# Hybrid conv, SSM and mixture-of-experts trunk: the Vector engine's per-job step count in the expert loop, and the scratch placement of the final norm

A Trainium2 kernel in raw Bass, reviewed for correctness before it was run.

## The reference

~~~python
import math
import jax, jax.numpy as jnp
from jax import lax
import numpy as np
D_MODEL = 2048
BATCH = 1
SEQ = 256
DEPTH = 1
CHUNK = 64
MIX_WIDTH = D_MODEL
CONV_CH = MIX_WIDTH // 2
SSM_CH = MIX_WIDTH - CONV_CH
CONV_WIDTH = 31
SSM_GROUP_WIDTH = 16
SSM_GROUPS = SSM_CH // SSM_GROUP_WIDTH
SSM_STATE = 64
IN_COLS = 2 * CONV_CH + 2 * SSM_CH
N_GROUPS = 4
EXPERTS_PER_GROUP = 8
TOP_K = 2
D_EXPERT = 512
EPS = 1e-6
kernel_name = 'hymba_conformer_s5_hmoe_trunk'
def rms_norm(x, g):
    xf = x.astype(jnp.float32)
    y = xf * lax.rsqrt(jnp.mean(xf * xf, axis=-1, keepdims=True) + EPS)
    return (y * g.astype(jnp.float32)).astype(x.dtype)
def layer_norm(x, g, b):
    xf = x.astype(jnp.float32)
    mu = jnp.mean(xf, axis=-1, keepdims=True)
    var = jnp.mean(jnp.square(xf - mu), axis=-1, keepdims=True)
    y = (xf - mu) * lax.rsqrt(var + EPS)
    return (y * g.astype(jnp.float32) + b.astype(jnp.float32)).astype(x.dtype)
def modulate(h, shift, scale):
    return h * (1.0 + scale[:, None, :]) + shift[:, None, :]
def conformer_conv(val, gate, dw_w, dw_b, ln_g, ln_b):
    z = val * jax.nn.sigmoid(gate)
    z = lax.conv_general_dilated(
        z, dw_w[:, None, :].astype(z.dtype), window_strides=(1,),
        padding=[(CONV_WIDTH - 1, 0)],
        dimension_numbers=('NWC', 'WIO', 'NWC'),
        feature_group_count=CONV_CH) + dw_b
    z = layer_norm(z, ln_g, ln_b)
    return jax.nn.silu(z)
def s5_ssm(u, gate, a_re, a_im, b_re, b_im, c_re, c_im, d_skip, log_dt):
    dtype = u.dtype
    bsz, seq, _ = u.shape
    f32 = jnp.float32
    uf = u.astype(f32).reshape(bsz, seq, SSM_GROUPS, SSM_GROUP_WIDTH)
    dt = jnp.exp(log_dt.astype(f32))[:, None]
    lr, li = a_re.astype(f32), a_im.astype(f32)
    mag = jnp.exp(lr * dt)
    ang = li * dt
    abar_re, abar_im = mag * jnp.cos(ang), mag * jnp.sin(ang)
    den = lr * lr + li * li
    nr, ni = abar_re - 1.0, abar_im
    f_re = (nr * lr + ni * li) / den
    f_im = (ni * lr - nr * li) / den
    br, bi = b_re.astype(f32), b_im.astype(f32)
    bb_re = f_re[..., None] * br - f_im[..., None] * bi
    bb_im = f_re[..., None] * bi + f_im[..., None] * br
    bu_re = jnp.einsum('blgh,gph->blgp', uf, bb_re)
    bu_im = jnp.einsum('blgh,gph->blgp', uf, bb_im)
    a_seq_re = jnp.broadcast_to(abar_re, (1, seq, SSM_GROUPS, SSM_STATE))
    a_seq_im = jnp.broadcast_to(abar_im, (1, seq, SSM_GROUPS, SSM_STATE))
    def combine(e1, e2):
        a1r, a1i, b1r, b1i = e1
        a2r, a2i, b2r, b2i = e2
        ar = a1r * a2r - a1i * a2i
        ai = a1r * a2i + a1i * a2r
        brr = a2r * b1r - a2i * b1i + b2r
        bii = a2r * b1i + a2i * b1r + b2i
        return (ar, ai, brr, bii)
    _, _, s_re, s_im = lax.associative_scan(combine, (a_seq_re, a_seq_im, bu_re, bu_im), axis=1)
    y = (jnp.einsum('blgp,ghp->blgh', s_re, c_re.astype(f32))
         - jnp.einsum('blgp,ghp->blgh', s_im, c_im.astype(f32)))
    y = y + uf * d_skip.astype(f32).reshape(SSM_GROUPS, SSM_GROUP_WIDTH)
    y = y.reshape(bsz, seq, SSM_CH)
    return (jax.nn.gelu(y) * jax.nn.sigmoid(gate.astype(f32))).astype(dtype)
def hier_moe(h, rg_w, rg_b, re_w, re_b, w_gate, w_up, w_down):
    bsz, seq, d = h.shape
    f32 = jnp.float32
    t = h.reshape(bsz * seq, d)
    g_logits = (t @ rg_w + rg_b).astype(f32)
    g_prob = jax.nn.softmax(g_logits, axis=-1)
    g_idx = jnp.argmax(g_logits, axis=-1)
    g_w = jnp.take_along_axis(g_prob, g_idx[:, None], axis=-1)
    e_logits = (jnp.einsum('td,gde->tge', t, re_w) + re_b).astype(f32)
    e_sel = jnp.take_along_axis(e_logits, g_idx[:, None, None], axis=1)[:, 0]
    top_v, top_i = lax.top_k(e_sel, TOP_K)
    top_w = jax.nn.softmax(top_v, axis=-1) * g_w
    e_w = jnp.sum(jax.nn.one_hot(top_i, EXPERTS_PER_GROUP, dtype=f32) * top_w[..., None], axis=1)
    comb = (jax.nn.one_hot(g_idx, N_GROUPS, dtype=f32)[:, :, None] * e_w[:, None, :]).astype(t.dtype)
    y = jnp.zeros_like(t)
    for g in range(N_GROUPS):
        a = jnp.einsum('td,edf->tef', t, w_gate[g])
        u = jnp.einsum('td,edf->tef', t, w_up[g])
        hm = jax.nn.silu(a) * u * comb[:, g, :, None]
        y = y + jnp.einsum('tef,efd->td', hm, w_down[g])
    return y.reshape(bsz, seq, d)
def setup_inputs(seed: int = 0) -> dict:
    key = jax.random.key(seed)
    ks = jax.random.split(key, 32)
    f32 = jnp.float32
    L, D = DEPTH, D_MODEL
    nrm = lambda k, shape, s: jax.random.normal(k, shape, f32) * s
    gain = lambda k, shape: 1.0 + 0.02 * jax.random.normal(k, shape, f32)
    n_idx = jnp.arange(SSM_STATE, dtype=f32)
    a_re = -0.5 + 0.01 * jax.random.normal(ks[10], (L, SSM_GROUPS, SSM_STATE), f32)
    a_im = math.pi * n_idx + 0.01 * jax.random.normal(ks[11], (L, SSM_GROUPS, SSM_STATE), f32)
    log_dt = jax.random.uniform(ks[18], (L, SSM_GROUPS), f32, math.log(1e-3), math.log(1e-1))
    return {
        'x': jax.random.normal(ks[0], (BATCH, SEQ, D), f32),
        'c': jax.random.normal(ks[1], (BATCH, D), f32),
        'w_ada': nrm(ks[2], (L, D, 6 * D), 0.5 * D ** -0.5),
        'b_ada': nrm(ks[3], (L, 6 * D), 0.02),
        'norm1_g': gain(ks[4], (L, D)),
        'w_in': nrm(ks[5], (L, D, IN_COLS), D ** -0.5),
        'conv_w': nrm(ks[6], (L, CONV_WIDTH, CONV_CH), CONV_WIDTH ** -0.5),
        'conv_b': nrm(ks[7], (L, CONV_CH), 0.02),
        'conv_ln_g': gain(ks[8], (L, CONV_CH)),
        'conv_ln_b': nrm(ks[9], (L, CONV_CH), 0.02),
        'ssm_a_re': a_re,
        'ssm_a_im': a_im,
        'ssm_b_re': nrm(ks[12], (L, SSM_GROUPS, SSM_STATE, SSM_GROUP_WIDTH), (2 * SSM_GROUP_WIDTH) ** -0.5),
        'ssm_b_im': nrm(ks[13], (L, SSM_GROUPS, SSM_STATE, SSM_GROUP_WIDTH), (2 * SSM_GROUP_WIDTH) ** -0.5),
        'ssm_c_re': nrm(ks[14], (L, SSM_GROUPS, SSM_GROUP_WIDTH, SSM_STATE), (2 * SSM_STATE) ** -0.5),
        'ssm_c_im': nrm(ks[15], (L, SSM_GROUPS, SSM_GROUP_WIDTH, SSM_STATE), (2 * SSM_STATE) ** -0.5),
        'ssm_d': nrm(ks[16], (L, SSM_CH), 1.0),
        'ssm_log_dt': log_dt,
        'out_norm_conv_g': gain(ks[17], (L, CONV_CH)),
        'out_norm_ssm_g': gain(ks[19], (L, SSM_CH)),
        'w_out': nrm(ks[20], (L, MIX_WIDTH, D), MIX_WIDTH ** -0.5),
        'norm2_g': gain(ks[21], (L, D)),
        'router_group_w': nrm(ks[22], (L, D, N_GROUPS), D ** -0.5),
        'router_group_b': nrm(ks[23], (L, N_GROUPS), 0.01),
        'router_expert_w': nrm(ks[24], (L, N_GROUPS, D, EXPERTS_PER_GROUP), D ** -0.5),
        'router_expert_b': nrm(ks[25], (L, N_GROUPS, EXPERTS_PER_GROUP), 0.01),
        'exp_w_gate': nrm(ks[26], (L, N_GROUPS, EXPERTS_PER_GROUP, D, D_EXPERT), D ** -0.5),
        'exp_w_up': nrm(ks[27], (L, N_GROUPS, EXPERTS_PER_GROUP, D, D_EXPERT), D ** -0.5),
        'exp_w_down': nrm(ks[28], (L, N_GROUPS, EXPERTS_PER_GROUP, D_EXPERT, D), D_EXPERT ** -0.5),
        'final_norm_g': gain(ks[29], (D,)),
    }
def reference(x, c, w_ada, b_ada, norm1_g, w_in, conv_w, conv_b, conv_ln_g, conv_ln_b,
              ssm_a_re, ssm_a_im, ssm_b_re, ssm_b_im, ssm_c_re, ssm_c_im, ssm_d, ssm_log_dt,
              out_norm_conv_g, out_norm_ssm_g, w_out, norm2_g,
              router_group_w, router_group_b, router_expert_w, router_expert_b,
              exp_w_gate, exp_w_up, exp_w_down, final_norm_g):
    c_act = jax.nn.silu(c)
    for l in range(DEPTH):
        mod = c_act @ w_ada[l] + b_ada[l]
        shift1, scale1, gate1, shift2, scale2, gate2 = jnp.split(mod, 6, axis=-1)
        h = modulate(rms_norm(x, norm1_g[l]), shift1, scale1)
        p = h @ w_in[l]
        o = 0
        conv_val = p[..., o:o + CONV_CH]; o += CONV_CH
        conv_gate = p[..., o:o + CONV_CH]; o += CONV_CH
        ssm_in = p[..., o:o + SSM_CH]; o += SSM_CH
        ssm_gate = p[..., o:o + SSM_CH]
        y_conv = conformer_conv(conv_val, conv_gate, conv_w[l], conv_b[l], conv_ln_g[l], conv_ln_b[l])
        y_ssm = s5_ssm(ssm_in, ssm_gate, ssm_a_re[l], ssm_a_im[l], ssm_b_re[l], ssm_b_im[l],
                       ssm_c_re[l], ssm_c_im[l], ssm_d[l], ssm_log_dt[l])
        y = jnp.concatenate([rms_norm(y_conv, out_norm_conv_g[l]),
                             rms_norm(y_ssm, out_norm_ssm_g[l])], axis=-1) @ w_out[l]
        x = x + gate1[:, None, :] * y
        h = modulate(rms_norm(x, norm2_g[l]), shift2, scale2)
        y = hier_moe(h, router_group_w[l], router_group_b[l], router_expert_w[l], router_expert_b[l],
                     exp_w_gate[l], exp_w_up[l], exp_w_down[l])
        x = x + gate2[:, None, :] * y
    return rms_norm(x, final_norm_g)
_drawn_inputs = setup_inputs
def setup_inputs(seed=0):
    import zlib
    import numpy as np
    out = dict(_drawn_inputs(seed))
    spreads = {}
    factors = {'norm1_g': 4.998,
     'conv_b': 4.071,
     'conv_ln_g': 5.516,
     'conv_ln_b': 8.0,
     'ssm_a_re': 64.0,
     'ssm_a_im': 3.22,
     'ssm_b_re': 16.407,
     'ssm_b_im': 24.891,
     'ssm_c_re': 4.102,
     'ssm_c_im': 3.747,
     'ssm_log_dt': 3.367,
     'out_norm_conv_g': 6.849,
     'out_norm_ssm_g': 5.464,
     'norm2_g': 3.822,
     'router_group_b': 7.467,
     'router_expert_b': 6.633,
     'final_norm_g': 8.095}
    for name, (base, spread) in spreads.items():
        noise = np.random.default_rng([zlib.crc32(name.encode()), seed]).standard_normal(out[name].shape)
        drawn = base * np.exp(spread * noise) if base else spread * noise
        out[name] = __import__('jax').numpy.asarray(drawn.astype(out[name].dtype))
    for name, factor in factors.items():
        out[name] = (out[name] * factor).astype(out[name].dtype)
    return out
~~~

## The kernel before

This version deadlocked:

~~~text
DeadlockException: Deadlock detected!
simulate(): machine quiescent with 23 timeline(s) still parked — deadlock:
  core 0 I-2686: parked on DeviceAcquire { device: Engine { engine: PE, component: WAIT_STAGE }, role: OTHER, parts: DeviceParts { mask: 65535, mode: 0 } }
  core 0 I-2686: parked on SemWait { wait: SyncWait { sync_type: semaphore, id: 205, ant_name: Some("picks_ready"), wait_mode: sem_ge_reg, wait_value: None, wait_reg: Some("PE_tmp_2683") }, receive_overhead_ns: 29 }
  core 0 I-2687: parked on DeviceAcquire { device: Engine { engine: PE, component: WAIT_STAGE }, role: OTHER, parts: DeviceParts { mask: 65535, mode: 0 } }
  core 0 I-2688: parked on DeviceAcquire { device: Engine { engine: PE, component: WAIT_STAGE }, role: OTHER, parts: DeviceParts { mask: 65535, mode: 0 } }
  core 0 I-2689: parked on DeviceAcquire { device: Engine { engine: PE, component: WAIT_STAGE }, role: OTHER, parts: DeviceParts { mask: 65535, mode: 0 } }
  core 0 I-3862: parked on SemWait { wait: SyncWait { sync_type: semaphore, id: 206, ant_name: Some("tokens_gathered"), wait_mode: sem_ge_reg, wait_value: None, wait_reg: Some("Activation_tmp_3859") }, receive_overhead_ns: 8 }
  core 0 I-3864: parked on DeviceAcquire { device: Engine { engine: Activation, component: WAIT_STAGE }, role: OTHER, parts: DeviceParts { mask: 65535, mode: 0 } }
[cut]
~~~

Parts that the change does not touch are left out, as marked.

~~~python
import math
from contextlib import ExitStack
import concourse.bass as bass
from concourse import mybir
ALU = mybir.AluOpType
ACT = mybir.ActivationFunctionType
AX = mybir.AxisListType
F32 = mybir.dt.float32
I32 = mybir.dt.int32
U32 = mybir.dt.uint32
P = 128
D = 2048
T = 256
TT = T // P
KD = D // P
CH = 1024
CT_ = CH // P
TAPS = 31
PAD = TAPS - 1
G, HG, S = 64, 16, 64
PAIRS = G // 2
QUADS = PAIRS // 4
HALF = T // 2
NG, NE, F = 4, 8, 512
EXP = NG * NE
SLOTS = 64
BE = 4
NB = EXP // BE
JOBS = (T // SLOTS) * NB
N = 512
EPS = 1e-6
MAGIC = 1.5 * 2.0 ** 23
TWO_PI_DOWN = 6.283185
PI_DOWN = 3.1415925
# ... lines 35 to 37 left out
RING = 12
UNIT = 2048
A_UNITS, B_UNITS, C_UNITS, D_UNITS = 32, 96, 16, 48
B_ORDER = [8, 9, 10, 11, 0, 1, 2, 3, 4, 5, 6, 7]
def ring_use(n):
    if n < A_UNITS:
        return n % 8, n // 8
    r, s = divmod(n - A_UNITS, RING)
    s = B_ORDER[s]
    return s, r + (4 if s < 8 else 0)
D_BASE = A_UNITS + B_UNITS + C_UNITS
D_USES = [13 if s < 8 else 10 for s in range(RING)]
CHUNKS = [(2048, "u"), (2560, "u"), (1024, "gate"), (0, "value"), (1536, "gate"), (512, "value"),
          (3072, "out_gate"), (3584, "out_gate")]
TURNED = {0: 0, 1: 4, 3: 0, 5: 4, 6: 0, 7: 4}
ADA_PARTS = [2, 3, 4, 5]
def side_jobs(g):
    jobs = []
    chunk, j = g // 4 - 1, g % 4
    if chunk in TURNED:
        jobs.append(("turn", chunk, j))
    if g >= 5 and (g - 5) % 2 == 0 and (g - 5) // 2 < QUADS:
        jobs.append(("drive", (g - 5) // 2))
    if g >= 8 and (g - 8) % 2 == 0 and (g - 8) // 2 < QUADS:
        jobs.append(("read", (g - 8) // 2))
    return jobs
SIDE = [j for g in range(36) for j in side_jobs(g) if j[0] != "drive"]
def side_number(job):
    return SIDE.index(job)
def trunk(nc, a, out):
    ctx = ExitStack()
    with ctx:
        def sb(name, shape, dt=F32):
            return ctx.enter_context(nc.sbuf_tensor(name, shape, dt))
        def sem(name):
            return ctx.enter_context(nc.semaphore(name))
        ring = sb("ring", [P, RING, UNIT])
        KB = 256
        arena = sb("arena", [P, 122 * KB])
        def at(kb, words, parts=P):
            o = int(kb * KB)
            return arena[0:parts, o:o + words]
        hT = at(0, 16 * KB).rearrange("p (k t) -> p k t", k=KD)
        cosT = at(16, 16 * KB).rearrange("p (q t) -> p q t", q=PAIRS)
        sinT = at(32, 16 * KB).rearrange("p (q t) -> p q t", q=PAIRS)
        uT = at(48, 8 * KB).rearrange("p (c t) -> p c t", c=CT_)
        zT = at(56, CT_ * (PAD + T)).rearrange("p (c t) -> p c t", c=CT_)
        rot = at(66, 32 * KB).rearrange("p (b w r t) -> p b w r t", b=2, w=2, r=4)
        driveT = at(98, 8 * KB).rearrange("p (c q s) -> p c q s", c=2, q=QUADS)
        readT = at(106, 8 * KB).rearrange("p (c q s) -> p c q s", c=2, q=QUADS)
        rows = at(114, 8 * KB).rearrange("p (b t n) -> p b t n", b=2, t=TT)
        sgT = at(98, 8 * KB).rearrange("p (c t) -> p c t", c=CT_)
        xr = at(66, 16 * KB).rearrange("p (t d) -> p t d", t=TT)
        bst = at(82, 16 * KB, 32).rearrange("p (c s) -> p c s", c=2)
        cst = at(48, 4 * KB).rearrange("p (c q s) -> p c q s", c=2, q=QUADS)
        cexp = at(52, 8 * KB).rearrange("p (c q g s) -> p c q g s", c=2, q=QUADS, g=2)
        cwst = at(60, 4 * KB, TAPS + 1)
        vst = at(64, P, 40)
        prm = at(98, 20 * P, 32).rearrange("p (n s) -> p n s", n=20)
        btmp = at(108, 4 * KB).rearrange("p (n f) -> p n f", n=2)
        bdiag = at(114, 8 * KB).rearrange("p (c r g h) -> p c r g h", c=2, r=PAIRS, g=2)
        conv = at(16, 8 * KB).rearrange("p (c t) -> p c t", c=CT_)
        sq = at(24, 8 * KB).rearrange("p (c t) -> p c t", c=CT_)
        stat = at(40, 4 * T).rearrange("p (n t) -> p n t", n=4)
        x1 = at(66, 16 * KB).rearrange("p (t d) -> p t d", t=TT)
        gate1 = at(82, 8 * KB)
        gtmp = at(90, 4 * KB).rearrange("p (b n) -> p b n", b=2)
        xn = at(0, 16 * KB).rearrange("p (t d) -> p t d", t=TT)
        xT = at(16, 16 * KB).rearrange("p (k t) -> p k t", k=KD)
        acc = at(32, 16 * KB).rearrange("p (t d) -> p t d", t=TT)
        yexp = at(48, 8 * KB).rearrange("p (n c) -> p n c", n=4)
        silu = at(56, 2 * KB)
        hid = at(58, 2 * KB)
        hidT = at(60, 2 * KB).rearrange("p (j s) -> p j s", j=4)
        pick = at(62, 2 * KB).rearrange("p (t s) -> p t s", t=TT)
        wpick = at(64, 2 * KB).rearrange("p (t s) -> p t s", t=TT)
        wpickT = at(90, 2 * KB).rearrange("p (r t) -> p r t", r=2)
        gate2 = at(98, 8 * KB)
        fgain = at(106, 8 * KB)
        junk = at(114, 8 * KB)
        ident = sb("ident", [P, P])
        iota = sb("iota", [P, SLOTS])
        ccol = sb("ccol", [P, KD])
        g1 = sb("g1", [P, KD])
        g2 = sb("g2", [P, KD])
        mod = sb("mod", [P, 6, KD])
        modrow = sb("modrow", [P, N])
        ss = sb("ss", [P, 8])
        rstd = sb("rstd", [P, 4])
        ldt = sb("ldt", [32, 2])
        dt = sb("dt", [32, 2])
        decay = sb("decay", [P, PAIRS])
        rot128 = sb("rot128", [P, 2, PAIRS])
        carry = sb("carry", [P, 3, 4, 2])
        vT = sb("vT", [P, 5, CT_])
        skip = sb("skip", [P, P])
        rbias = sb("rbias", [NG + EXP, 1])
        halfpi = sb("halfpi", [P, 1])
        eps = sb("eps", [P, 1])
        odd = sb("odd", [P, 2])
        cwT = at(65, 256).rearrange("p (c t) -> p c t", c=CT_)
        bada = at(64.5, 6 * KD).rearrange("p (m k) -> p m k", m=6)
        par = at(112, 4 * PAIRS).rearrange("p (n q) -> p n q", n=4)
        iota_i = at(112.5, P).bitcast(I32)
        steps = at(113, HALF)
        part_i = at(113.5, 1).bitcast(I32)
        place = [int(94 * KB)]
        def small(shape, dt_=F32, parts=P):
            words = math.prod(shape)
            v = arena[0:parts, place[0]:place[0] + words]
            place[0] += words
            if dt_ != F32:
                v = v.bitcast(dt_)
            if len(shape) == 2:
                v = v.rearrange("p (a b) -> p a b", a=shape[0])
            if len(shape) == 3:
                v = v.rearrange("p (a b c) -> p a b c", a=shape[0], b=shape[1])
            return v
        before = small([P])
        ones = small([P])
        mean_w = small([P])
        lgT = small([T], parts=NG + EXP)
        sel = small([TT, 3, EXP])
        comb = small([TT, EXP])
        assert place[0] <= 98 * KB
        place = [int(92 * KB)]
        lg = small([TT, NG + EXP])
        gp = small([TT, 8])
        top = small([TT, 8])
        topi = small([TT, 8], U32)
        etop = small([TT, 8])
        etopi = small([TT, 8], U32)
        rt = small([TT, 16])
        rank = small([TT, EXP])
        rankc = small([TT, BE])
        counts = small([EXP])
        assert place[0] <= 94 * KB
        bada2 = at(45, 6 * KD).rearrange("p (m k) -> p m k", m=6)
        wr = at(114, KD * (NG + EXP)).rearrange("p (k e) -> p k e", k=KD)
        wrg = at(117, KD * NG).rearrange("p (k g) -> p k g", k=KD)
        wre = at(118, NG * KD * NE).rearrange("p (g k e) -> p g k e", g=NG, k=KD)
        jm = at(118, JOBS * JOBS).rearrange("p (j x) -> p j x", j=JOBS)
        jb = at(114, 6 * JOBS).rearrange("p (j x) -> p j x", j=6)
        jobtab = at(116, 2 * JOBS).rearrange("p (j x) -> p j x", j=2)
        jobi = at(116.5, JOBS, 1).bitcast(I32)
        jobn = at(117, 1, 1).bitcast(I32)
        ps = ctx.enter_context(nc.psum_tensor("ps", [P, 8, N], F32))
        mod_dram = nc.dram_tensor("mod_scratch", [6, D], F32, kind="Internal").ap()
        gate_dram = nc.dram_tensor("gate_scratch", [2, D], F32, kind="Internal").ap()
        landed = [sem(f"unit_landed_{s}") for s in range(RING)]
        consumed = sem("units_consumed")
        x_landed = sem("x_landed")
        c_landed = sem("c_landed")
        setup_landed = sem("setup_landed")
        bada_landed = sem("ada_bias_landed")
# ... lines 193 to 317 left out
        C_ORDER = [(n, q) for n in range(3) for q in (2, 3)] + [(n, q) for n in range(3) for q in (0, 1)] \
            + [(3, q) for q in (2, 3, 0, 1)]
        OUT_BANKS = [(0, 1), (4, 5), (2, 3), (0, 1)]
        block = ctx.enter_context(nc.Block())
        @block.sync
        def _(sp):
# ... lines 324 to 335 left out
            for m in range(B_UNITS):
# ... lines 337 to 339 left out
                if kind == "in":
                    c0 = CHUNKS[i][0]
                    start(n, s, ring[:, s, :].rearrange("p (k n) -> p k n", k=4),
                          w_in[:, 4 * k:4 * k + 4, c0:c0 + N])
                else:
                    c0 = ADA_PARTS[i] * D
                    start(n, s, ring[:, s, :], w_ada[k, :, c0:c0 + D])
# ... lines 347 to 354 left out
            def job_units(j, e0):
                m = 0
                for pr in range(2):
                    for stage in range(3):
                        for u in range(4):
                            for x in range(2):
# ... lines 361 to 363 left out
                                if stage < 2:
                                    w = (w_gate, w_up)[stage]
                                    src = w[bass.ds(e, 1), :, u * UNIT:(u + 1) * UNIT].rearrange("e p n -> (e p) n")
                                    dst = ring[:, s, :]
                                else:
                                    src = w_down[bass.ds(e, 1), :, :, u * N:(u + 1) * N].rearrange("e p j n -> (e p) j n")
                                    dst = ring[:, s, :].rearrange("p (j n) -> p j n", j=4)
# ... lines 371 to 385 left out
        def _(pe):
# ... lines 387 to 429 left out
            for b in range(8):
                for q in range(4):
                    c, qq = (b % 4) // 2, (b % 2) * 4 + q
                    if b < 4:
                        src = bdiag[:, c, :, :, :].rearrange("p r g h -> p (r g h)")[:, qq * P:(qq + 1) * P]
                    else:
                        src = cexp[:, c, qq, :, :].rearrange("p g s -> p (g s)")
                    if b >= 4:
# ... lines 438 to 440 left out
            def side(g):
                for job in side_jobs(g):
# ... lines 443 to 457 left out
                    if job[0] == "turn":
# ... lines 459 to 462 left out
                        for t in range(TT):
                            last = tr(ps[:, 3, t * P:(t + 1) * P], rows[:, i % 2, t, j * P:(j + 1) * P], P)
                    else:
                        q = job[1]
                        pe.wait_ge(states_ready, q + 1)
                        pe.wait_ge(skip_ready, q + 1)
                        b = q % 2
                        mm(ps[:, 3, 0:T], skip[:, :], uT[:, q, :], start=True, stop=False, skip_group_check=True)
                        for c, w, x in ((0, 0, 0), (0, 1, 1), (1, 0, 1), (1, 1, 0)):
                            for r in range(4):
                                last = mm(ps[32 * r:32 * r + 32, 3, 0:T], readT[:, c, q, 32 * r:32 * r + 32],
                                          rot[:, b, w, r, x * T:(x + 1) * T], start=False,
                                          stop=(c == 1 and w == 1), skip_group_check=True)
                    last.then_inc(side_done, 1)
            for it in range(8):
                for u in range(4):
                    for kind in range(3):
                        n = A_UNITS + it * RING + 3 * u + kind
                        s, use = ring_use(n)
                        if kind == 0:
# ... lines 483 to 495 left out
                            last.then_inc(consumed, 1)
                        else:
                            m = it * 8 + 2 * u + kind - 1
                            if m % KD == 0:
# ... lines 500 to 514 left out
            def out_units(ms):
                for m in ms:
                    c, q = C_ORDER[m]
                    s, use = ring_use(A_UNITS + B_UNITS + m)
                    pe.wait_ge(landed[s], 16 * (use + 1))
                    src, k0 = (uT, 4 * q - 8) if q >= 2 else (conv, 4 * q)
                    if m == 0:
                        pe.wait_ge(rows_ready, 16)
# ... lines 523 to 572 left out
            mm(ps[:, 2, 0:EXP], before, sel[:, 0, 2, :], start=True, stop=True)
            mm(ps[:, 2, EXP:2 * EXP], before, sel[:, 1, 2, :], start=True, stop=False)
            mm(ps[:, 2, EXP:2 * EXP], ones, sel[:, 0, 2, :], start=False, stop=True)
            mm(ps[:, 2, 2 * EXP:3 * EXP], ones, sel[:, 0, 2, :], start=True, stop=False)
            mm(ps[:, 2, 2 * EXP:3 * EXP], ones, sel[:, 1, 2, :], start=False, stop=True).then_inc(rank_done, 1)
            def job(j):
                pe.wait_ge(picks_ready, j + 1)
# ... lines 580 to 593 left out
                for pr in range(2):
                    for stage in range(3):
# ... lines 596 to 601 left out
                        def combine(n):
# ... lines 603 to 605 left out
                            for t in range(TT):
                                if n or pr:
                                    pe.wait_ge(added, j * 16 + pr * 8 + 2 * n + t - 1)
                                mm(ps[:, 6 + t, :], wpickT[:, pr, t * P:(t + 1) * P], yexp[:, n, :],
                                   start=True, stop=True).then_inc(combined, 1)
                        for u in range(4):
                            for x in range(2):
# ... lines 613 to 615 left out
                                for kk in range(4):
                                    if stage < 2:
                                        k = 4 * u + kk
                                        slot = (2 * pr + x) * SLOTS
                                        last = mm(ps[half, stage, :], xT[:, k, slot:slot + SLOTS],
                                                  ring[:, s, kk * N:(kk + 1) * N], start=(k == 0),
                                                  stop=(k == KD - 1), skip_group_check=True)
                                    else:
                                        last = mm(ps[half, 2 + u % 2, :], hidT[:, kk, half],
                                                  ring[:, s, kk * N:(kk + 1) * N], start=(kk == 0),
# ... lines 626 to 632 left out
                        if stage < 2:
                            pe.drain().then_inc((gate_done, up_done)[stage], 1)
                        else:
                            combine(3)
            with pe.Fori(0, NB) as j:
# ... lines 638 to 644 left out
        def _(act):
            A = nc.scalar.activation
# ... lines 647 to 719 left out
            for b in range(8):
                c, q = (b % 4) // 2, (b % 2) * 4
                act.wait_ge(bc_turned, b + 1)
                dst = (driveT if b < 4 else readT)[:, c, q:q + 4, :].rearrange("p q s -> p (q s)")
                nc.scalar.copy(dst, ps[:, 4 + b % 4, :]).then_inc(bc_stored, 1)
            act.wait_ge(pads_ready, 1)
            def side(g):
                for job in side_jobs(g):
# ... lines 728 to 731 left out
                    if job[0] == "turn":
# ... lines 733 to 736 left out
                        nc.scalar.copy(dst, ps[:, 3, 0:T]).then_inc(side_stored, 1)
                    else:
                        A(uT[:, job[1], :], ps[:, 3, 0:T], ACT.Gelu_apprx_tanh).then_inc(side_stored, 1)
            for it in range(8):
# ... lines 741 to 748 left out
                for t in range(TT):
                    f = ACT.Sigmoid if kind in ("gate", "out_gate") else ACT.Copy
                    A(rows[:, it % 2, t, :], ps[:, t, :], f).then_inc(rows_ready, 1)
                if it % 2:
# ... lines 753 to 825 left out
            for t in range(TT):
                act.wait_ge(fin_sq_in, t + 1)
                if t:
                    act.wait_ge(fin_sq, t)
                A(junk, x1[:, t, :], ACT.Square, accum_out=ss[:, t:t + 1]).then_inc(fin_sq, 1)
                act.wait_ge(fin_var, t + 1)
                A(rstd[:, 2 + t:3 + t], rstd[:, t:t + 1], ACT.Sqrt).then_inc(fin_root, 1)
        @block.gpsimd
        def _(pool):
# ... lines 835 to 848 left out
            def diagonal(q):
                if q:
                    pool.wait_ge(side_done, side_number(("read", q - 1)) + 1)
                gp_.tensor_scalar(skip[:, :], ident[:, :], vT[:, 4, q:q + 1], None, ALU.mult).then_inc(skip_ready, 1)
            pool.wait_ge(cw_stored, 1)
            for q in range(QUADS):
# ... lines 855 to 876 left out
            for r in range(rounds):
                rb = slice(r * NB, (r + 1) * NB)
                if r:
                    link(gp_.tensor_scalar(over, counts, float(r * SLOTS), None, ALU.is_gt))
                    link(gp_.tensor_tensor(jm[:, 1, 0:16], over[:, 0:EXP:2], over[:, 1:EXP:2], ALU.add))
                    link(gp_.tensor_tensor(flag[:, rb], jm[:, 1, 0:16:2], jm[:, 1, 1:16:2], ALU.add))
                    link(gp_.tensor_scalar(flag[:, rb], flag[:, rb], 1.0, None, ALU.min))
                link(gp_.tensor_scalar(e0[:, rb], iota[:, 0:NB], float(BE), None, ALU.mult))
                link(gp_.memset(r0[:, rb], float(r * SLOTS)))
            link(gp_.memset(jm, 1.0))
# ... lines 887 to 900 left out
            for i, val in enumerate((e0, r0)):
                link(gp_.tensor_tensor(jm, pos.unsqueeze(1).to_broadcast([P, JOBS, JOBS]),
                                       iota[:, 0:JOBS].unsqueeze(2).to_broadcast([P, JOBS, JOBS]), ALU.subtract))
                link(gp_.tensor_scalar(jm, jm, 0.0, None, ALU.is_equal))
                link(gp_.tensor_tensor(jm, jm, val.unsqueeze(1).to_broadcast([P, JOBS, JOBS]), ALU.mult))
                row_sums(jobtab[:, i, :])
            gp_.tensor_copy(jobi, jobtab[0:1, 0, :]).then_inc(jobs_ready, 1)
        @block.vector
        def _(dve):
            V = nc.vector
# ... lines 911 to 926 left out
            for t in range(TT):
                V.tensor_scalar(xr[:, t, :], xr[:, t, :], rstd[:, t:t + 1], None, ALU.mult).then_inc(x_normed, 1)
            re, im, red, ang, k_, r_ = (prm[:, i, :] for i in range(6))
            mag, sin_, cos_, absr, turns = (prm[:, i, :] for i in (6, 7, 8, 9, 10))
# ... lines 931 to 937 left out
            link(V.tensor_scalar(k_, ang, 1.0 / (2 * math.pi), MAGIC, ALU.mult, ALU.add))
            link(V.tensor_scalar(k_, k_, MAGIC, None, ALU.subtract))
            link(V.scalar_tensor_tensor(r_, k_, -C1, ang, ALU.mult, ALU.add))
            link(V.scalar_tensor_tensor(r_, k_, -C2, r_, ALU.mult, ALU.add))
            link(V.scalar_tensor_tensor(r_, k_, -C3, r_, ALU.mult, ALU.add))
            link(V.tensor_scalar(r_, r_, PI_DOWN, -PI_DOWN, ALU.min, ALU.max))
            V.tensor_scalar(turns, r_, 1.0 / (2 * math.pi), None, ALU.mult).then_inc(angle_in, 1)
            dve.wait_ge(decay_ready, 1)
            dve.wait_ge(angle_ready, 3)
            link(V.tensor_tensor(nr, mag, cos_, ALU.mult))
            link(V.tensor_tensor(ni, mag, sin_, ALU.mult))
            link(V.tensor_scalar(nr, nr, 1.0, None, ALU.subtract))
            link(V.tensor_tensor(t1, re, re, ALU.mult))
            link(V.tensor_tensor(t2, im, im, ALU.mult))
# ... lines 952 to 965 left out
            for c in range(2):
                for g in range(2):
                    ins = V.tensor_scalar(cexp[:, c, :, g, :], cst[:, c, :, :], odd[:, g:g + 1], None, ALU.mult)
                    if c == 0 or g == 0:
                        link(ins)
                    else:
                        ins.then_inc(cexp_ready, 1)
            dve.wait_ge(params_turned, 1)
# ... lines 974 to 981 left out
            for c, (p1, p2, op) in enumerate(((b_re, b_im, ALU.subtract), (b_im, b_re, ALU.add))):
                link(V.tensor_tensor(m1, p1, fr, ALU.mult))
                link(V.tensor_tensor(m2, p2, fi, ALU.mult))
                for g in range(2):
                    half = slice(64 * g, 64 * g + 64)
                    ins = V.tensor_tensor(bdiag[half, c, :, g, :], m1[half], m2[half], op)
                    if c == 1 and g == 1:
                        ins.then_inc(bdiag_ready, 1)
                    else:
                        link(ins)
            dve.wait_ge(late_landed, 16 * 5)
# ... lines 993 to 998 left out
            link(V.tensor_tensor(cosT, cosT, sinT, ALU.subtract))
            link(V.tensor_scalar(rot128[:, 0, :], par[:, 1, :], float(HALF), None, ALU.mult))
            link(V.tensor_scalar(rot128[:, 1, :], rot128[:, 0, :], MAGIC, MAGIC, ALU.add, ALU.subtract))
            V.tensor_tensor(rot128[:, 0, :], rot128[:, 0, :], rot128[:, 1, :], ALU.subtract).then_inc(phase_ready, 1)
# ... lines 1003 to 1011 left out
            for q in range(QUADS):
# ... lines 1013 to 1029 left out
                for half in range(2):
                    for r in range(4):
                        m = decay[:, 4 * q + r:4 * q + r + 1].to_broadcast([P, HALF])
                        for x in range(2):
                            z = r1[:, r, x * T + half * HALF:x * T + (half + 1) * HALF]
                            init = carry[:, 2, r, x:x + 1] if half else 0.0
                            n[0] += 1
                            V.tensor_tensor_scan(z, m, z, init, ALU.mult, ALU.add).then_inc(vec_order, 1)
# ... lines 1038 to 1046 left out
                link(V.scalar_tensor_tensor(r2[:, :, 0:T], r1[:, :, 0:T], -1.0, r1[:, :, 0:T], ALU.mult, ALU.bypass)
                     if False else V.tensor_scalar(r2[:, :, 0:T], r1[:, :, 0:T], -1.0, None, ALU.mult))
                link(V.tensor_tensor(r2v[:, :, 0:2, :], r2v[:, :, 0:2, :], s2, ALU.mult))
                link(V.tensor_tensor(r2v[:, :, 2:4, :], r1v[:, :, 2:4, :], s2, ALU.mult))
# ... lines 1051 to 1053 left out
            for h in range(2):
                dve.wait_ge(side_stored, side_number(("turn", 3 + 2 * h, 3)) + 1)
                for j in range(TAPS):
                    for i in range(4):
                        c = 4 * h + i
                        z = zT[:, c, j:j + T]
                        if j == 0:
                            ins = V.tensor_scalar(conv[:, c, :], z, cwT[:, c, 0:1], cwT[:, c, TAPS:TAPS + 1],
                                                  ALU.mult, ALU.add)
                        else:
                            dve.wait_ge(conv_step, done - 3)
                            ins = V.scalar_tensor_tensor(conv[:, c, :], z, cwT[:, c, j:j + 1], conv[:, c, :],
# ... lines 1066 to 1088 left out
            dve.wait_ge(rooted, 3)
            link(V.reciprocal(stat[:, 2, :], stat[:, 2, :]))
            for c in range(CT_):
                V.scalar_tensor_tensor(conv[:, c, :], conv[:, c, :], vT[:, 2, c:c + 1], stat[:, 2, :], ALU.mult,
                                       ALU.mult).then_inc(yc_ready, 1)
            dve.wait_ge(gate_landed, 16)
            dve.wait_ge(x_again, 16)
            for m in range(8):
                c, t = divmod(m, 2)
                dve.wait_ge(out_done, c + 1)
                link(V.tensor_tensor(gtmp[:, t, :], ps[:, OUT_BANKS[c][t], :], gate1[:, c * N:(c + 1) * N], ALU.mult))
                cc = slice(c * N, (c + 1) * N)
                V.tensor_tensor(x1[:, t, cc], x1[:, t, cc], gtmp[:, t, :], ALU.add).then_inc(x1_ready, 1)
                dve.wait_ge(x1_ready, m + 1)
            dve.wait_ge(x1_squares, 8)
            link(V.tensor_reduce(rstd[:, 0:2], ss[:, :].rearrange("p (t c) -> p t c", t=TT), AX.X, ALU.add))
            V.tensor_scalar(rstd[:, 0:2], rstd[:, 0:2], 1.0 / D, EPS, ALU.mult, ALU.add).then_inc(n2_var, 1)
            dve.wait_ge(n2_root, 1)
            V.reciprocal(rstd[:, 0:2], rstd[:, 2:4]).then_inc(n2_rstd, 1)
            dve.wait_ge(n2_rstd, 1)
            V.tensor_scalar(xn[:, 0, :], x1[:, 0, :], rstd[:, 0:1], None, ALU.mult).then_inc(xn_ready[0], 1)
            for b in range(0, 8, 2):
                dve.wait_ge(xn_turned, b + 1)
                for i in range(2):
                    k = 2 * b + i
                    V.tensor_scalar(xT[:, k, :], ps[:, 4 + b % 4, i * T:(i + 1) * T], mod[:, 4, k:k + 1],
                                    mod[:, 3, k:k + 1], ALU.mult, ALU.add).then_inc(h2_even, 1)
            link(V.memset(acc, 0.0))
            link(V.memset(gp[:, :, :], -3.0e38))
            dve.wait_ge(logits_turned, 1)
            link(V.tensor_copy(lg[:, :, :], ps[:, 1, 0:128].rearrange("p (t e) -> p t e", t=TT)[:, :, 0:NG + EXP]))
            link(V.tensor_copy(gp[:, :, 0:NG], lg[:, :, 0:NG]))
            for t in range(TT):
                link(V.max(top[:, t, :], gp[:, t, :]))
                link(V.max_index(topi[:, t, :], top[:, t, :], gp[:, t, :]))
            V.tensor_tensor(rt[:, :, 0:4], lg[:, :, 0:NG], top[:, :, 0:1].to_broadcast([P, TT, NG]),
                            ALU.subtract).then_inc(exp_in, 1)
            gi = rt[:, :, 4:5]
            link(V.tensor_copy(gi, topi[:, :, 0:1]))
            onehot = comb[:, :, 0:NG]
            link(V.tensor_tensor(onehot, iota[:, 0:NG].unsqueeze(1).to_broadcast([P, TT, NG]),
                                 gi.to_broadcast([P, TT, NG]), ALU.is_equal))
            masked = sel[:, :, 0, :].rearrange("p t (e g) -> p t e g", g=NG)
            link(V.tensor_tensor(masked, lg[:, :, NG:].rearrange("p t (g e) -> p t e g", g=NG),
                                 onehot.unsqueeze(2).to_broadcast([P, TT, NE, NG]), ALU.mult))
            esel = rank[:, :, 0:NE]
            link(V.tensor_reduce(esel, masked, AX.X, ALU.add))
            for t in range(TT):
                link(V.max(etop[:, t, :], esel[:, t, :]))
                link(V.max_index(etopi[:, t, :], etop[:, t, :], esel[:, t, :]))
            V.tensor_tensor(rt[:, :, 5:6], etop[:, :, 1:2], etop[:, :, 0:1], ALU.subtract).then_inc(exp_in, 1)
            link(V.tensor_copy(rt[:, :, 8:10], etopi[:, :, 0:2]))
            link(V.scalar_tensor_tensor(rt[:, :, 8:10], gi.to_broadcast([P, TT, 2]), float(NE), rt[:, :, 8:10],
                                        ALU.mult, ALU.add))
            io = iota[:, 0:EXP].unsqueeze(1).to_broadcast([P, TT, EXP])
            for i in range(2):
                link(V.tensor_tensor(sel[:, :, i, :], io, rt[:, :, 8 + i:9 + i].to_broadcast([P, TT, EXP]), ALU.is_equal))
            V.tensor_tensor(sel[:, :, 2, :], sel[:, :, 0, :], sel[:, :, 1, :], ALU.add).then_inc(sel_ready, 1)
            dve.wait_ge(exp_done, 2)
            link(V.tensor_reduce(rt[:, :, 10:11], rt[:, :, 0:4], AX.X, ALU.add))
            link(V.tensor_scalar(rt[:, :, 11:12], rt[:, :, 6:7], 1.0, None, ALU.add))
            link(V.tensor_tensor(rt[:, :, 10:11], rt[:, :, 10:11], rt[:, :, 11:12], ALU.mult))
            link(V.reciprocal(rt[:, :, 12:13], rt[:, :, 10:11]))
            link(V.tensor_tensor(rt[:, :, 13:14], rt[:, :, 12:13], rt[:, :, 6:7], ALU.mult))
            dve.wait_ge(sel_ready, 1)
            for i in range(2):
                link(V.tensor_tensor(sel[:, :, i, :], sel[:, :, i, :], rt[:, :, 12 + i:13 + i].to_broadcast([P, TT, EXP]),
                                     ALU.mult))
            link(V.tensor_tensor(comb[:, :, :], sel[:, :, 0, :], sel[:, :, 1, :], ALU.add))
            dve.wait_ge(rank_done, 1)
            link(V.scalar_tensor_tensor(rank[:, :, :], ps[:, 2, 0:2 * EXP].rearrange("p (t e) -> p t e", t=TT), 1.0,
                                        sel[:, :, 2, :], ALU.add, ALU.mult))
            link(V.tensor_scalar(rank[:, :, :], rank[:, :, :], 1.0, None, ALU.subtract))
            V.tensor_copy(counts, ps[:, 2, 2 * EXP:3 * EXP]).then_inc(counts_ready, 1)
            dve.wait_ge(counts_ready, 1)
            JOB_STEPS = 7
            def job(j, e0, first_rank):
                c = [0]
                def step(ins):
                    c[0] += 1
                    ins.then_inc(job_order, 1)
                    dve.wait_ge(job_order, j * JOB_STEPS + c[0])
                if first_rank is None:
                    step(V.tensor_copy(rankc[:, :, :], rank[:, :, bass.ds(e0, BE)]))
                else:
                    step(V.tensor_scalar(rankc[:, :, :], rank[:, :, bass.ds(e0, BE)], first_rank, None, ALU.subtract))
                for t in range(TT):
                    step(V.tensor_tensor(pick[:, t, :].rearrange("p (e s) -> p e s", e=BE),
                                         iota[:, 0:SLOTS].unsqueeze(1).to_broadcast([P, BE, SLOTS]),
                                         rankc[:, t, :].unsqueeze(2).to_broadcast([P, BE, SLOTS]), ALU.is_equal))
                step(V.tensor_copy(rankc[:, :, :], comb[:, :, bass.ds(e0, BE)]))
                for t in range(TT):
                    ins = V.tensor_tensor(wpick[:, t, :].rearrange("p (e s) -> p e s", e=BE),
                                          pick[:, t, :].rearrange("p (e s) -> p e s", e=BE),
                                          rankc[:, t, :].unsqueeze(2).to_broadcast([P, BE, SLOTS]), ALU.mult)
                    if t == 0:
                        step(ins)
                    else:
                        ins.then_inc(picks_ready, 1)
                for k in range(0, KD, 2):
                    dve.wait_ge(gathered, j * KD + k + 1)
                    V.tensor_scalar(xT[:, k, :], ps[:, 4, 0:T], mod[:, 4, k:k + 1], mod[:, 3, k:k + 1], ALU.mult,
                                    ALU.add).then_inc(tok_even, 1)
                dve.wait_ge(picks_turned, j + 1)
                step(V.tensor_copy(wpickT[:, 0, :], ps[:, 6, 0:T]))
                step(V.tensor_copy(wpickT[:, 1, :], ps[:, 7, 0:T])) if False else None
                V.tensor_copy(wpickT[:, 1, :], ps[:, 7, 0:T]).then_inc(scatter_ready, 1)
                for pr in range(2):
                    dve.wait_ge(up_done, j * 2 + pr + 1)
                    dve.wait_ge(gate_silu, j * 2 + pr + 1)
                    V.tensor_tensor(hid, silu, ps[:, 1, :], ALU.mult).then_inc(hidden_ready, 1)
                    for m in range(8):
                        nn, t = divmod(m, 2)
                        cc = slice(nn * N, (nn + 1) * N)
                        dve.wait_ge(combined, j * 16 + pr * 8 + m + 1)
                        V.tensor_tensor(acc[:, t, cc], acc[:, t, cc], ps[:, 6 + t, :], ALU.add).then_inc(added, 1)
                        dve.wait_ge(added, j * 16 + pr * 8 + m + 1)
                c[0] += 0
                assert c[0] == JOB_STEPS - 1 + 0 or c[0] == JOB_STEPS, c
            with dve.Fori(0, NB) as j:
                job(j, j * BE, None)
            dve.wait_ge(jobs_ready, 1)
            n_jobs = dve.value_load(jobn[0:1, 0:1], min_val=NB, max_val=JOBS)
            with dve.If(n_jobs > NB):
                with dve.Fori(NB, n_jobs) as j:
                    e0 = dve.value_load(jobi[0:1, bass.ds(j, 1)], min_val=0, max_val=EXP - BE)
                    job(j, e0, jobtab[:, 1, bass.ds(j, 1)])
            f = [0]
            def flink(ins):
                f[0] += 1
                ins.then_inc(fin_order, 1)
                dve.wait_ge(fin_order, f[0])
            dve.wait_ge(gate_landed, 32)
            dve.wait_ge(gain_landed, 16)
            for t in range(TT):
                flink(V.tensor_tensor(acc[:, t, :], acc[:, t, :], gate2, ALU.mult))
                V.tensor_tensor(x1[:, t, :], x1[:, t, :], acc[:, t, :], ALU.add).then_inc(fin_sq_in, 1)
            for t in range(TT):
                dve.wait_ge(fin_sq, t + 1)
                V.tensor_scalar(rstd[:, t:t + 1], ss[:, t:t + 1], 1.0 / D, EPS, ALU.mult, ALU.add).then_inc(fin_var, 1)
                dve.wait_ge(fin_root, t + 1)
                flink(V.reciprocal(rstd[:, t:t + 1], rstd[:, 2 + t:3 + t]))
                V.scalar_tensor_tensor(acc[:, t, :], x1[:, t, :], rstd[:, t:t + 1], fgain, ALU.mult,
                                       ALU.mult).then_inc(fin_out, 1)
NAMES = ["x", "c", "w_ada", "b_ada", "norm1_g", "w_in", "conv_w", "conv_b", "conv_ln_g", "conv_ln_b", "ssm_a_re",
         "ssm_a_im", "ssm_b_re", "ssm_b_im", "ssm_c_re", "ssm_c_im", "ssm_d", "ssm_log_dt", "out_norm_conv_g",
         "out_norm_ssm_g", "w_out", "norm2_g", "router_group_w", "router_group_b", "router_expert_w",
         "router_expert_b", "exp_w_gate", "exp_w_up", "exp_w_down", "final_norm_g"]
def kernel(**inputs):
    import numpy as np
    import concourse.bacc as bacc
    from concourse.bass_utils import run_bass_kernel_spmd
    nc = bacc.Bacc("TRN2", target_bir_lowering=False, num_devices=1, dynamic_dma_scratch_size=1024)
    arrays, aps = {}, {}
    for name in NAMES:
        arr = np.ascontiguousarray(inputs[name])
        arrays[f"in_{name}"] = arr
        aps[name] = nc.dram_tensor(f"in_{name}", arr.shape, mybir.dt.from_np(arr.dtype), kind="ExternalInput").ap()
    out = nc.dram_tensor("out_x", [1, T, D], F32, kind="ExternalOutput").ap()
    trunk(nc, aps, out)
    got = run_bass_kernel_spmd(nc, [arrays], core_ids=[0])
    return got.results[0]["out_x"]
~~~

## The change

The kernel runs a whole conformer/S5/hierarchical-MoE layer on one core. Its expert phase is a runtime loop over jobs of four experts with 64 slots each, in which Sync, PE, Activation and Vector wait on semaphore values computed from the job number. The change makes the Vector engine's per-job stride on `job_order` equal to the number of ordered steps a job issues, with an exact assert. It also moves the throwaway output of the final sum of squares away from the job tables, onto the token buffer that is no longer needed by then.

~~~diff
--- before.py
+++ after.py
@@ -113,9 +113,9 @@
         wpick = at(64, 2 * KB).rearrange("p (t s) -> p t s", t=TT)
         wpickT = at(90, 2 * KB).rearrange("p (r t) -> p r t", r=2)
         gate2 = at(98, 8 * KB)
         fgain = at(106, 8 * KB)
-        junk = at(114, 8 * KB)
+        junk = at(16, 8 * KB)
         ident = sb("ident", [P, P])
         iota = sb("iota", [P, SLOTS])
         ccol = sb("ccol", [P, KD])
         g1 = sb("g1", [P, KD])
@@ -1160,9 +1160,9 @@
                                         sel[:, :, 2, :], ALU.add, ALU.mult))
             link(V.tensor_scalar(rank[:, :, :], rank[:, :, :], 1.0, None, ALU.subtract))
             V.tensor_copy(counts, ps[:, 2, 2 * EXP:3 * EXP]).then_inc(counts_ready, 1)
             dve.wait_ge(counts_ready, 1)
-            JOB_STEPS = 7
+            JOB_STEPS = 6
             def job(j, e0, first_rank):
                 c = [0]
                 def step(ins):
                     c[0] += 1
@@ -1190,9 +1190,8 @@
                     V.tensor_scalar(xT[:, k, :], ps[:, 4, 0:T], mod[:, 4, k:k + 1], mod[:, 3, k:k + 1], ALU.mult,
                                     ALU.add).then_inc(tok_even, 1)
                 dve.wait_ge(picks_turned, j + 1)
                 step(V.tensor_copy(wpickT[:, 0, :], ps[:, 6, 0:T]))
-                step(V.tensor_copy(wpickT[:, 1, :], ps[:, 7, 0:T])) if False else None
                 V.tensor_copy(wpickT[:, 1, :], ps[:, 7, 0:T]).then_inc(scatter_ready, 1)
                 for pr in range(2):
                     dve.wait_ge(up_done, j * 2 + pr + 1)
                     dve.wait_ge(gate_silu, j * 2 + pr + 1)
@@ -1202,10 +1201,9 @@
                         cc = slice(nn * N, (nn + 1) * N)
                         dve.wait_ge(combined, j * 16 + pr * 8 + m + 1)
                         V.tensor_tensor(acc[:, t, cc], acc[:, t, cc], ps[:, 6 + t, :], ALU.add).then_inc(added, 1)
                         dve.wait_ge(added, j * 16 + pr * 8 + m + 1)
-                c[0] += 0
-                assert c[0] == JOB_STEPS - 1 + 0 or c[0] == JOB_STEPS, c
+                assert c[0] == JOB_STEPS
             with dve.Fori(0, NB) as j:
                 job(j, j * BE, None)
             dve.wait_ge(jobs_ready, 1)
             n_jobs = dve.value_load(jobn[0:1, 0:1], min_val=NB, max_val=JOBS)
~~~

## The check

The check is the build for the chip, then a run in the instruction-level simulator with its race detector on. The run must end, and the outputs must be finite and agree with the reference within bounds. The ways it can end:

A. it passes
B. a data race: two accesses to the same memory (SBUF, PSUM or DRAM) that nothing orders, a PSUM bank conflict among them
C. a semaphore race: a wait that different increments can meet, or an increment or clear that is not ordered with a wait and can change what the wait sees
D. deadlock or hang: instructions wait on each other for ever, whether the build finds the cycle, the simulator stops, or the run times out
E. NaN or inf turns up in an output or on the way
F. wrong values: finite, but they differ from the reference by more than the check allows
G. a read of memory that was never written or still holds another tile's data, or an access out of bounds
H. the build refuses the kernel: no space, an operand or instruction that the hardware rules do not allow, or a check of the builder such as low-precision accumulation
I. the chip stops the program with an error

## The review, before the run

**Step count.** In `job`, `step` runs once for the `rankc` copy or subtract, twice for `pick`, once for the `comb` copy, once for `wpick` at `t == 0`, and once for `wpickT[:, 0, :]`. That is 6 on both branches of `first_rank`. The deleted `step(...) if False else None` never executed.

With a stride of 7, trip 1 waited for 1*7+1 = 8 when `job_order` could only reach 7. This matches PE parked on `picks_ready` and Activation on `tokens_gathered`. With 6, trip j starts at 6j and each wait equals its own increment. The second loop starts at j = NB = 8, where the count is 48, so it continues correctly. `assert c[0] == JOB_STEPS` holds.

**Other Vector counts per trip.**
- `picks_ready` rises by 1, and PE waits for j+1.
- `up_done`, `gate_silu` and `hidden_ready` go by 2j+pr+1.
- `combined` and `added` rise by 16, matching `j * 16 + pr * 8 + m + 1`.
- PE's wait of `... + 2 * n + t - 1` covers the add at m-2, which last read bank 6+t. At pr=1, n=0 it covers the adds of the previous pair.

**Reuse across trips.**
- `rankc`: the last `wpick` read has no direct Vector wait. PE waits on it through `picks_ready`, and Vector then waits on `gathered`.
- `pick`, `wpick`, `wpickT`, `xT`: PE's reads precede the last `combined` of the job, which Vector waits on before trip j+1.
- Banks 6 and 7: PE turns the weights there only after `picks_ready` of the new trip. That follows the last `added` wait.
- `hid`: it is rewritten only after the next `up_done`, which PE signals from a drain after its earlier reads.

**`junk` at 16..24.** It overlaps `conv`, `cosT` and the first half of `xT`. The visible use is the final Square, after `act.wait_ge(fin_sq_in, t + 1)`. Vector increments that only after the last `combined`, so PE's `xT` reads are finished. Activation's and Vector's own `xT` writes are ordered through PE.

The old place covered `jobi`, `jobn` and `jobtab`. `jobn` at 117 lay under it, and another engine's late read of the job count had no visible order against the Square. The new place removes that. An earlier use of `junk` in the omitted Activation lines, such as the x1 squares, would collide with `conv` while PE still reads it. None is shown. At the old address it would also have lain over the router weights `wr`.

**Final norm.** The t=1 Square waits on `fin_sq`. `fin_var`, `fin_root` and `fin_order` (2 products plus 2 reciprocals) count out without a cycle. `acc[:, t, :]` is overwritten after `fin_sq`, which follows the add that read it.

**Routing numerics.** Unselected ranks become -1 and match no slot. Ranks of 64 or more fall to later rounds. The two weights are 1/(sum·(1+e^d)) and that times e^d, as in the reference. Empty slots hold finite shift values with zero weight.

**Ring.** B and C are 112 units over 12 slots, starting with 8..11. Slots 0–7 have 13 uses and slots 8–11 have 10, as `D_USES` says. A job is 48 units, 4 per slot.

**Least trust.** Hidden PE and Activation job waits for trips 1 to 7, the conditional extra jobs, and the output store were not reached by the earlier run. The whole result had not been compared either. The old run did carry PE and Activation through trip 0, which supports the earlier phases. No visible line gives a failure.

Chances: A 52%, B 14%, C 3%, D 6%, E 2%, F 17%, G 3%, H 2%, I 1%.

Forecast: A

## The result

The version passed the check.

## Why

**Step stride, the place that decided it.** Each step runs `ins.then_inc(job_order, 1)` and then `dve.wait_ge(job_order, j * JOB_STEPS + c[0])`. A job makes six steps: one `rankc` copy or subtract, two `pick` compares, the `comb` copy, the first `wpick` product, and the first `wpickT` copy. The second `wpick` product and the second `wpickT` copy stand outside the count and carry `picks_ready` and `scatter_ready`.

With `JOB_STEPS = 6`, trip j starts at 6j, so each wait asks for exactly what its own instruction supplies. Over `Fori(0, NB)`, with NB = 8, the count ends at 48. That is where the second loop's first trip starts.

The earlier version had stride 7. Its trip 0 ends at 6. In trip 1 the first step raises the count to 7 and then waits for 8. The increment to 8 belongs to the next step, which stands behind that wait in the same stream, so the Vector engine waits on itself.

PE's `pe.wait_ge(picks_ready, j + 1)` heads its job. The matching increment stands on the last `wpick` product, later in the Vector job than the stuck step, so PE waits for Vector. The dump shows PE parked on `picks_ready` and Activation on `tokens_gathered`. The code behind `tokens_gathered` is left out.

**The builder's check.** The old assert accepted `c[0] == JOB_STEPS - 1 + 0`, so six steps with stride 7 built. `assert c[0] == JOB_STEPS` refuses that.

A stride of 5 is refused by both asserts; without an assert it would have failed differently. Trip 1's first wait would ask for 6, which trip 0 had already reached. The wait would not cover its own instruction, and the dependent Vector reads would lose their order (not run). The Trainium skill's page "VectorE: DVE Perf Modes" says program order alone does not make a same-engine read-after-write safe.

**`junk` at 16.** The 2048 words lie over the first half of `xT`. The final Square follows `act.wait_ge(fin_sq_in, t + 1)`. Vector raises `fin_sq_in` after its last wait on `combined`. PE signals `combined` after the gate and up products that read `xT`. The second Square's overwrite of `junk` is ordered by `act.wait_ge(fin_sq, t)`.

At 114 the same write would have covered `jobi` and `jobn`. Vector's own load of `jobn` precedes `fin_sq_in`, but a late load by another engine has no order in the lines shown. The old version stopped before the final norm, so that conflict was not run.

**Reuse between trips.** Vector follows each add into `acc` with `dve.wait_ge(added, ...)`, counted at 16 per job. PE takes banks 6 and 7 again behind `added`, and behind the next trip's `picks_ready`. The last read of `rankc` reaches Vector's next write through `picks_ready`, PE and `gathered`.

**Final norm.** Both `fin_sq_in` increments come before Vector's first `fin_sq` wait. `fin_var` and `fin_root` then alternate by t, so no cycle forms.

**What is not settled.** The two edits were run together. A stride of 6 with `junk` left at 114 was not run. Nothing shows whether the job count exceeded 8, so the body under `dve.If(n_jobs > NB)` may never have executed. The left-out PE, Activation and Sync lines are supported only by the pass.

## On a chip

The pass covers one set of inputs in the simulator; a run on a chip is not shown. The Trainium skill's page "ScalarE: Activation LUTs" says the chip's functions are table approximations with per-function error budgets, so values feeding the router could differ slightly from the reference, and a near tie in the top-2 choice could then pick another expert. That last step is inferred from `V.max` and `V.max_index` in the code.

## The review in hindsight

The deciding step was the count of `step` calls on both branches of `first_rank`, followed by the second trip: the old code waited for 8 with 7 available, and the new one meets every wait with its own increment. The review also carried the count to 48 at the hand-over between the two loops, and followed the new `junk` back through `fin_sq_in` and `combined` to the last `xT` read.

One statement is firmer than its evidence: "The old run did carry PE and Activation through trip 0". The parked waits hold their values in registers and the dump is cut, so the trip is not printed. For PE it follows from counting: Vector's five steps before that increment pass in trip 0, which raises `picks_ready` to 1, so a wait still parked belongs to a later trip. For Activation the increments of `tokens_gathered` are left out, so the statement stays an inference.

The review could also have noted that the old assert's first alternative let the mismatched stride through the build.

## What to carry to other kernels

Where a wait value is trip times stride plus step, count the increments per trip and compare them with the stride on the second trip, because trip 0 passes with any stride. Where the waiting engine also makes the increments, a stride too large parks it on itself; by the same count, one too small lets a wait pass on the previous trip's increments. Make the builder's assert an exact equality. When scratch moves, find the last readers and writers of the new address, on every engine, and the waits that order them before the write.
